# A change to a kernel

A Trainium2 kernel in raw Bass. Each change is traced through the code before it is run; then its result is given, and at the end why.

## The inputs

From the reference program:

~~~python
D_MODEL = 1024
BATCH = 1
SEQ = 1024
DEPTH = 1
DEC_BATCH = 8
DEC_SEQ = 1
PAST_LEN = 512
PAGE_SIZE = 128
D_MIX = D_MODEL
D_GROUP = D_MIX // 4
HEAD_DIM = D_GROUP // 4
H_FOX = D_GROUP // HEAD_DIM
H_NSA = D_GROUP // HEAD_DIM
G_NSA = 2
H_MEM = D_GROUP // HEAD_DIM
D_FOX = H_FOX * HEAD_DIM
D_NSA = H_NSA * HEAD_DIM
D_POOL = D_GROUP
D_MEMX = H_MEM * HEAD_DIM
KV_NSA = G_NSA * HEAD_DIM
POOL_WINDOWS = (2, 4, 8, 16)
N_POOL_GROUPS = len(POOL_WINDOWS)
POOL_GW = D_POOL // N_POOL_GROUPS
POOL_BUF = max(POOL_WINDOWS) - 1
N_MEM = 256
NSA_BLOCK = 64
NSA_TOPN = 16
NSA_WINDOW = 512
NSA_CMP_HID = 256
Q_BLOCK = 128
FGT_BIAS_MEAN = 3.0
RMS_EPS = 1e-6
NEG_INF = -1e30
FORCE_SCORE = 1e4
D_IN = 3 * D_FOX + H_FOX + D_NSA + 6 * KV_NSA + 3 * H_NSA + D_POOL + D_MEMX + D_MIX
kernel_name = "hymba_fox_nsa_pool_decoder_step"
F32 = jnp.float32
_drawn_inputs = setup_inputs
def setup_inputs(seed: int = 0) -> dict:
    key = jax.random.key(seed)
    k = jax.random.split(key, 24)
    n_pages = PAST_LEN // PAGE_SIZE
    n_used = DEC_BATCH * n_pages
    n_phys = n_used + max(1, n_used // 4)
    w_buf = min(NSA_WINDOW, PAST_LEN)
    def nrm(kk, shape, s=1.0):
        return s * jax.random.normal(kk, shape, F32)
    return {
        "x_prompt": nrm(k[0], (BATCH, SEQ, D_MODEL)),
        "x_sample": nrm(k[1], (DEC_BATCH, DEC_SEQ, D_MODEL)),
        "cache_fox_kv": nrm(k[2], (DEPTH, n_phys, PAGE_SIZE, 2, H_FOX, HEAD_DIM)),
        "cache_fox_lf": jax.nn.log_sigmoid(FGT_BIAS_MEAN + nrm(k[3], (DEPTH, n_phys, PAGE_SIZE, H_FOX))),
        "cache_nsa_kv": nrm(k[4], (DEPTH, n_phys, PAGE_SIZE, 4, G_NSA, HEAD_DIM)),
        "state_nsa_win": nrm(k[5], (DEPTH, DEC_BATCH, w_buf, 2, G_NSA, HEAD_DIM)),
        "state_pool": nrm(k[6], (DEPTH, DEC_BATCH, POOL_BUF, D_POOL)),
        "cache_mem_kv": nrm(k[7], (DEPTH, DEC_BATCH, N_MEM, 2, H_MEM, HEAD_DIM)),
        "page_table": jax.random.permutation(k[8], n_phys)[:n_used].reshape(DEC_BATCH, n_pages).astype(jnp.int32),
        "mem_prompt": nrm(k[9], (BATCH, N_MEM, D_MODEL)),
        "norm_g": 1.0 + nrm(k[10], (DEPTH, D_MODEL), 0.05),
        "w_in": nrm(k[11], (DEPTH, D_MODEL, D_IN), D_MODEL ** -0.5),
        "b_fgt": FGT_BIAS_MEAN + nrm(k[12], (DEPTH, H_FOX), 0.5),
        "nsa_pe": nrm(k[13], (DEPTH, 2, NSA_BLOCK, HEAD_DIM), 0.1),
        "nsa_w1": nrm(k[14], (DEPTH, 2, NSA_BLOCK * HEAD_DIM, NSA_CMP_HID), (NSA_BLOCK * HEAD_DIM) ** -0.5),
        "nsa_w2": nrm(k[15], (DEPTH, 2, NSA_CMP_HID, HEAD_DIM), (NSA_CMP_HID / 2.0) ** -0.5),
        "pool_w": nrm(k[16], (DEPTH, N_POOL_GROUPS, POOL_GW, POOL_GW), POOL_GW ** -0.5),
        "pool_scale": 1.0 + nrm(k[17], (DEPTH, D_POOL), 0.1),
        "w_mem_kv": nrm(k[18], (DEPTH, D_MODEL, 2 * D_MEMX), D_MODEL ** -0.5),
        "w_out": nrm(k[19], (DEPTH, D_MIX, D_MODEL), D_MIX ** -0.5),
        "final_g": 1.0 + nrm(k[20], (D_MODEL,), 0.05),
    }
def setup_inputs(seed=0):
    import zlib
    import numpy as np
    out = dict(_drawn_inputs(seed))
    spreads = {}
    factors = {'cache_fox_lf': 4.847, 'nsa_pe': 4.883}
    for name, (base, spread) in spreads.items():
        noise = np.random.default_rng([zlib.crc32(name.encode()), seed]).standard_normal(out[name].shape)
        drawn = base * np.exp(spread * noise) if base else spread * noise
        out[name] = jnp.asarray(drawn.astype(out[name].dtype))
    for name, factor in factors.items():
        out[name] = (out[name] * factor).astype(out[name].dtype)
    return out
~~~

## The kernel

This version passes the check below. Parts that the changes do not touch are left out, as marked.

~~~python
from contextlib import ExitStack
import concourse.bass as bass
from concourse import mybir
F32 = mybir.dt.float32
F32R = mybir.dt.float32r
BF16 = mybir.dt.bfloat16
I32 = mybir.dt.int32
ALU = mybir.AluOpType
ACT = mybir.ActivationFunctionType
AX = mybir.AxisListType
P = 128
D = 1024
KC = D // P
T = 1024
NB = 8
TT = T + NB
NQ = T // P
H = 4
DH = 64
# ... lines 20 to 26 left out
CH = TT // 3
# ... lines 28 to 37 left out
TILES = [("memq", 0, C_MEMQ), ("memq", 1, C_MEMQ + 128),
# ... lines 39 to 46 left out
AT = {(w, j): m for m, (w, j, _) in enumerate(TILES)}
DVE_TAKES = [sum(1 for w, _, _ in TILES[:m] if w not in ("z", "gate")) for m in range(NT + 1)]
# ... lines 49 to 52 left out
def attention_units():
    mem = [("mem", j, i2, 0, 4) for i2 in range(NQ // 2) for j in range(2)]
    fox = [("fox", j, i, 0, i + 1) for i in (3, 7, 6, 5, 4, 2, 1, 0) for j in range(2)]
    nsa = [("sel", j, i, 0, i + 1) for i in range(NQ) for j in range(2)]
    nsa += [("win", j, i, max(0, i - WIN_T), min(i, WIN_T) + 1) for i in range(NQ) for j in range(2)]
    return mem, fox, sorted(nsa, key=lambda u: (u[4] != 4, -u[4]))
MEM_U, FOX_U, NSA_U = attention_units()
UNITS = MEM_U + FOX_U + NSA_U
WIN_U = next(u for u in range(len(UNITS)) if UNITS[u][0] == "win" and UNITS[u][2] >= WIN_T)
NSA_0 = len(MEM_U) + len(FOX_U)
# ... lines 63 to 74 stand in the diff
         ("project", 3), ("pair", 2), ("pair", 3), ("take", 3), ("project", 4), ("natural", 3), ("take", 4),
         ("project", 5), ("natural", 4), ("take", 5), ("project", 6), ("pair", 4), ("pair", 5), ("take", 6),
         ("project", 7), ("natural", 6), ("take", 7), ("first", 0), ("natural", 7), ("project", 8), ("take", 8),
         ("attend", 0),
         ("chunk", 27), ("gates", 0), ("pair", 6), ("chunk", 28), ("chunk", 29), ("take", 9),
# ... lines 80 to 98 left out
O_AT = {"fox": 0, "mem": 2, "sel": 4, "win": 4, "pool": 6}
CHUNK = [0, 1, 6, 7, 2, 3, 4, 5]
Q_AT = {"mem": 2, "fox": 0, "sel": 0, "win": 0}
K_AT = {"mem": 6, "fox": 4, "sel": 4, "win": 6}
PHASE = [(0, len(MEM_U)), (len(MEM_U), len(MEM_U) + len(FOX_U)), (len(MEM_U) + len(FOX_U), len(UNITS))]
ZK = AT["z", 3]
KEY_SLOT = {(i, c): 2 * i + c for i in range(4) for c in range(2)}
def score_bank(u, e):
    if u in (PHASE[0][0], PHASE[1][0], PHASE[2][0]):
        return 4 + e
    if u == PHASE[2][0] + 1:
        return 3 + e
    return 2 * e + (u % 2 if UNITS[u][4] <= 4 else 0)
def prob_slot(u):
    return u % 2 * 2048
# ... lines 114 to 117 left out
def build(nc, x_p, x_s, c_fox, c_lf, c_nsa, st_win, st_pool, c_mem, ptab, mem_p, norm_g, w_in, b_f, pe_, w1,
# ... lines 119 to 121 left out
    with ExitStack() as ctx:
        def sb(name, shape, dt=F32):
            return ctx.enter_context(nc.sbuf_tensor(name, shape, dt))
# ... lines 125 to 127 left out
        def sem(name):
            return ctx.enter_context(nc.semaphore(name))
# ... lines 130 to 146 left out
        PPR = twin("PR", [P, 4 * 1024])
# ... lines 148 to 151 left out
        identr = sb("identr", [P, P], F32R)
        identb = sb("identb", [P, P], BF16)
# ... lines 154 to 161 left out
        fga = sb("fga", [P, NQ + 1, 16])
        bfb = sb("bfb", [P, H])
        stat = sb("stat", [P, 64])
# ... lines 165 to 186 left out
        XC = cs
        ptb = sb("ptb", [1, NB * NPG], I32)
        oTs = VS
        Z_COLS = [(j, slice(0, T)) for j in range(7)] + [(7, slice(0, CH)), (7, slice(CH, 2 * CH)), (7, slice(2 * CH, T))]
# ... lines 191 to 199 left out
        def sums_at(u):
            if UNITS[u][0] == "mem":
                return KW[:, u % 2 * 256:(u % 2 + 1) * 256], VW[:, 0:256]
            if UNITS[u][0] == "fox":
                return KW[:, u % 2 * P:(u % 2 + 1) * P], KW[:, 256:256 + P]
            return XT[:, u % 2 * P:(u % 2 + 1) * P], XT[:, 512:512 + P]
        def sums_twin(u):
            if UNITS[u][0] == "mem":
                return KWR[:, u % 2 * 256:(u % 2 + 1) * 256]
            return (KWR if UNITS[u][0] == "fox" else XTR)[:, u % 2 * P:(u % 2 + 1) * P]
        def item_dst(rows_x, rows_mem, i, half):
            k = slice(4 * half, 4 * half + 4)
            if i < 9:
                return rows_x[:, k, i * P:i * P + (NB if i == 8 else P)]
# ... lines 214 to 221 stand in the diff
        MASK = sb("MASK", [P, NB, H])
        SELM = sb("SELM", [P, 96])
        OACC = sb("OACC", [P, DH])
        peT = sb("peT", [P, 2 * NJ])
# ... lines 226 to 228 left out
        hh = HH[:, 0:KC * TT].rearrange("p (k t) -> p k t", k=KC)
        hl = HL[:, 0:KC * TT].rearrange("p (k t) -> p k t", k=KC)
# ... lines 231 to 250 left out
        HS = KW[:, 0:2 * R_ALL].rearrange("p (a r) -> p a r", a=2)
        PS = ctx.enter_context(nc.psum_tensor("PS", [P, 8, 512], F32))
        def bk(i):
            return PS[:, i, :]
# ... lines 255 to 261 stand in the diff
            return FT[:, :, R_PROMPT:R_ALL].rearrange("p j (g b n) -> p b g n j", g=2, b=NB)[:, n]
        def ft_prompt(par, g):
            return FT[par * DH:(par + 1) * DH, :, g * NCB:(g + 1) * NCB].rearrange("p j n -> p n j")
        def xt_pairs(par, g):
# ... lines 266 to 306 left out
        s_nm = sem("s_nm")
        s_P = sem("s_P")
        s_pT = sem("s_pT")
        s_cD = sem("s_cD")
# ... lines 311 to 316 stand in the diff
        s_fm = sem("s_fm")
        s_cst = sem("s_cst")
        s_pc = sem("s_pc")
        s_pb = sem("s_pb")
# ... lines 321 to 365 left out
        s_gate = sem("s_gate")
# ... lines 367 to 412 left out
        def _(pe):
            mm, tr = nc.tensor.matmul, nc.tensor.transpose
# ... lines 415 to 488 left out
            def project_part(m, c):
# ... lines 490 to 492 left out
                t = slice(c * CH, (c + 1) * CH)
# ... lines 494 to 497 left out
            def project_chunk(m, c):
# ... lines 499 to 502 left out
                t = slice(c * CH, (c + 1) * CH)
# ... lines 504 to 509 left out
            def natural(m):
# ... lines 511 to 515 left out
                for side, tiles in enumerate(halves):
                    out = spare_job(side, spare[side]) if spare else job_a() if side == 0 else job_d()
                    for n, t in enumerate(tiles):
                        if what == "memk":
                            last = tr(out[:, n * P:(n + 1) * P].bitcast(F32R), AUGR[:, 6 + TILES[m][1], t * P:(t + 1) * P],
                                      identr[:, :])
                        elif what == "foxk":
                            last = tr(out[:, n * P:(n + 1) * P].bitcast(F32R), AUGR[:, 4 + TILES[m][1], t * P:(t + 1) * P],
                                      identr[:, :])
                        elif what in ("ks", "kw"):
                            slot = {"ks": 4, "kw": 6}[what]
                            for a in range(2):
                                last = tr(out[:, n * P + a * DH:n * P + a * DH + DH].bitcast(F32R),
                                          AUGR[0:DH, slot + a, t * P:(t + 1) * P], identr[0:DH, 0:DH])
                        else:
                            last = tr(out[:, n * P:(n + 1) * P].bitcast(F32R), XTR[:, t * P:(t + 1) * P], identr[:, :])
                    last.then_inc(s_TA if side == 0 else s_TD, 1)
            def scores(u):
                what, j, i, k0, nk = UNITS[u]
                done = u - 2 if nk <= 4 and u and UNITS[u - 1][4] <= 4 else u - 1
                if done >= 0 and UNITS[done][0] == "mem":
                    pe.wait_ge(s_P, 2 * (done + 1))
# ... lines 538 to 540 left out
                if what == "mem":
                    for a in range(2):
                        for e in range(2):
                            r = slice(e * DH, (e + 1) * DH)
                            last = mm(bk(score_bank(u, e))[:, a * NMEM:(a + 1) * NMEM],
                                      q[r, (2 * i + a) * P:(2 * i + a + 1) * P], k[r, 0:NMEM], start=True, stop=True)
# ... lines 547 to 579 stand in the diff
                        v = {"fox": nat[:, t, 256 + h * DH:256 + (h + 1) * DH],
                             "mem": nat[:, t, 256 + h * DH:256 + (h + 1) * DH],
# ... lines 582 to 595 stand in the diff
                turn_p(u0)
                if u0 == 0:
                    taken(8)
                elif u0 == FOX_0:
                    taken(12)
                scores(u0 + 1)
                if u0 == NSA_0:
                    taken(20)
                for u in range(u0 + 2, u1 + 2):
                    if u < u1:
                        scores(u)
                    weigh_v(u - 2)
                    if u - 1 < u1:
                        turn_p(u - 1)
                pe.wait_ge(s_on, u1)
                pe.wait_ge(s_cA, even(G0[u1]))
                pe.wait_ge(s_cD, odd(G0[u1]))
            def pair_job(n, kind):
                out = job_a() if n % 2 == 0 else job_d()
                pe.wait_ge(s_pair[n], 64 * (kind + 1))
                for a in range(2):
                    q = 16 * kind + 2 * n + a
                    for g in range(2):
                        for r in range(2):
                            last = mm(out[r * DH:(r + 1) * DH, (2 * g + a) * P:(2 * g + a + 1) * P],
# ... lines 621 to 623 left out
            def pe_turn():
                pe.wait_ge(s_cst, 96)
                out = job_d()
                for kind in range(2):
                    last = tr(out[:, kind * NJ:(kind + 1) * NJ], pes[:, kind, :], ident[64:96, 64:96])
                last.then_inc(s_TD, 1)
            def compress(kind):
# ... lines 631 to 635 left out
                for c in range(8):
                    n = 8 * kind + c
                    pe.wait_ge(s_w1[n % 4], 16 * (n // 4 + 1))
                    for jj in range(4):
                        j = 4 * c + jj
                        for e in range(2):
                            last = mm(bk(3 * kind + e)[:, 0:R_ALL + 1], w1s[:, n % 4, jj, e * P:(e + 1) * P], FT[:, j, :],
# ... lines 643 to 703 left out
            def cmp_out(j):
# ... lines 705 to 707 left out
                for half in range(2):
                    out = job_a() if half == 0 else job_d()
                    p0 = (1536, 3328)[half]
# ... lines 711 to 740 left out
            def keys_t(b):
                for jn, (side, br, blocks) in enumerate(JOBS):
# ... lines 743 to 754 left out
                    for n, (pg, a) in enumerate(blocks):
                        at = br * 1024 + pg * width + a * P
# ... lines 757 to 796 left out
            def sample_values():
# ... lines 798 to 819 left out
                tr(out[0:NB * SCB, P:P + 32], XC[0:32, 16:16 + NB * SCB], ident[0:32, 0:32]).then_inc(s_TD, 1)
# ... lines 821 to 842 left out
            def values_new():
# ... lines 844 to 847 left out
                mm(PS[64:96, 6, 0:P], PTn[:, 64:96], VNEW[:, 5 * P:6 * P], start=True, stop=True).then_inc(s_vn, 1)
            def values_turn():
                pe.wait_ge(s_vt, 1)
                mm(bk(7)[0:DH, 0:96], OACC[:, :], SELM[:, :], start=True, stop=True).then_inc(s_vo, 1)
# ... lines 852 to 953 left out
        def _(act):
            act1 = nc.scalar.activation
            nA, own = [0], [0]
            def link(ins):
                own[0] += 1
                ins.then_inc(s_a, 1)
                act.wait_ge(s_a, own[0])
# ... lines 961 to 966 left out
            def copy(out, in_, scale=None):
                if scale is None:
                    return act1(out, in_, ACT.Copy)
                return act1(out, in_, ACT.Copy, scale=scale)
# ... lines 971 to 980 left out
            def hi(i):
                rows = NB if i == 8 else P
                for half in range(2):
                    act.wait_ge(s_itT, 2 * i + half + 1)
                    src = bk(6 + half).rearrange("p (k t) -> p k t", k=4)[:, :, 0:rows]
                    copy(item_dst(hh, mth, i, half), src).then_inc(s_hi, 1)
            def take(m):
                what, j, _ = TILES[m]
# ... lines 989 to 993 left out
                if what == "gate":
                    act.wait_ge(s_TD, mark["natural", 7][1])
                    copy(cut(XT[0:48, :]), PS[0:48, 3 * s:3 * s + 3, 0:CH]).then_inc(s_eva, 1)
                elif what == "z":
                    act1(cut(AUG[:, j, :]), PS[:, 3 * s:3 * s + 3, 0:CH], ACT.Silu).then_inc(s_eva, 1)
                elif what == "memk":
                    copy(AUG[0:DH, 6 + j, 0:NMEM], bk(3 * s)[0:DH, 0:NMEM]).then_inc(s_eva, 1)
                elif what == "memv":
# ... lines 1002 to 1004 left out
                    copy(XT[0:DH, 0:NMEM], bk(3 * s)[0:DH, 0:NMEM]).then_inc(s_eva, 1)
# ... lines 1006 to 1009 left out
                elif what in KNI:
                    slot = {"foxk": 4 + j, "ks": 4, "kw": 6}[what]
                    copy(KNs[:, KNI[what] + 2 * j, :], news)
                    if what != "foxk":
                        copy(cut(AUG[DH:P, slot, :]), src)
                    copy(cut(AUG[0:DH, slot, :]), src).then_inc(s_eva, 1)
                else:
                    copy(VS[0:DH, VSI[what, j], :], news)
                    if what == "pool":
                        copy(cut(PP[0:DH, j * 1056 + 15:j * 1056 + 15 + TT]), src).then_inc(s_eva, 1)
                    else:
                        xt_free(act, m, s_fta)
                        copy(cut(XT[0:DH, :]), src).then_inc(s_eva, 1)
            def gate_hi(t):
# ... lines 1024 to 1029 left out
                copy(part_of(TH, t), gated(t)).then_inc(s_gh, 1)
            def out_hi(j):
                act.wait_ge(s_wo[j], 16)
                copy(woh[:, :, j * P:(j + 1) * P], wo_raw(j)).then_inc(s_woh, 1)
# ... lines 1034 to 1040 left out
            def natural(m):
                what, j, _ = TILES[m]
# ... lines 1043 to 1045 left out
                dst, c = nat_place(what, j)
                copy(dst[:, 0:n, c:c + P], out[:, 0:n * P].rearrange("p (t c) -> p t c", c=P)).then_inc(s_fA, 1)
            def exps(u):
                for e in range(2):
                    act.wait_ge(s_nm, 2 * u + e + 1)
                    if u >= 2 and UNITS[u][0] == "mem":
                        act.wait_ge(s_pT, G0[u - 1])
                    c, nk = prob_slot(u) + e * 1024, UNITS[u][4]
                    if UNITS[u][0] == "mem":
                        for a in range(2):
                            k = 4 * (u % 4) + 2 * e + a
                            last = act1(PP[:, c + a * NMEM:c + (a + 1) * NMEM],
                                        bk(score_bank(u, e))[:, a * NMEM:(a + 1) * NMEM], ACT.Exp,
                                        bias=stat[:, k:k + 1], accum_out=stat[:, 16 + k:17 + k])
                    else:
                        k = 4 * (u % 4) + e
# ... lines 1062 to 1083 stand in the diff
                act.dma_start(dst, src).then_inc(s_cst, 16)
            act.dma_start(gbc, norm_g.partition_broadcast(P)).then_inc(s_gb, 16)
            const(bfb[:, :], b_f.partition_broadcast(P))
            const(pes[:, :, :], pe_[0].rearrange("k (j r) d -> j k (r d)", r=2))
# ... lines 1088 to 1092 left out
            for step, n in STEPS:
# ... lines 1094 to 1104 left out
                elif step == "pair" and n % 2 == 0:
# ... lines 1106 to 1108 left out
                    done(copy(ft_cols(n % 8), out.rearrange("p (g n j) -> p g n j", g=2, n=8)))
                elif step == "first":
                    exps(PHASE[n][0])
                elif step == "attend":
                    attend(*PHASE[n])
                elif step == "gates":
                    act.wait_ge(s_fgv, 1)
                    act1(fga[:, :, 0:H], fga[:, :, 0:H], ACT.Exp, scale=-1.0)
                    act1(fga[:, :, H:16], FG[:, :, H:16], ACT.Exp, scale=-1.0).then_inc(s_fga, 1)
                    act.wait_ge(s_fga, 1)
                    act1(fga[:, :, 0:H], fga[:, :, 0:H], ACT.Ln, bias=1.0).then_inc(s_fga, 1)
                elif step == "gather":
# ... lines 1121 to 1123 left out
                    for par in range(2):
                        last = copy(ft_prompt(par, 0), xt_pairs(par, 0))
                    last.then_inc(s_fta, 1)
                elif step == "compress":
                    act.wait_ge(s_w1u, 8 * (n + 1))
                    for a in range(2):
                        link(copy(peb[:, a:a + 1], bk(3 * n + a)[:, R_ALL:R_ALL + 1]))
# ... lines 1131 to 1210 left out
        def _(dve):
            v = nc.vector
            nD, own = [0], [0]
            def link(ins):
                own[0] += 1
                ins.then_inc(s_v, 1)
                dve.wait_ge(s_v, own[0])
# ... lines 1218 to 1223 left out
            def normalise(i):
# ... lines 1225 to 1232 left out
                v.scalar_tensor_tensor(out=xn[0:rows, i % 2, :], in0=xr[0:rows, i % 4, :],
                                       scalar=rms[0:rows, 16 + i:17 + i], in1=gbc[0:rows, :],
                                       op0=ALU.mult, op1=ALU.mult).then_inc(s_xn, 1)
# ... lines 1236 to 1242 left out
            def take(m):
                what, j, _ = TILES[m]
# ... lines 1245 to 1258 left out
                elif what in QNI:
                    v.tensor_scalar(QNs[:, QNI[what] + 2 * j + 1, :], news, SCALE, None, ALU.mult)
                    last = v.tensor_scalar(cut(AUG[DH:P, 2 + j if what == "memq" else j, :]), src,
                                           SCALE / SLOPES[2 * j + 1] if what == "nsaq" else SCALE, None, ALU.mult)
# ... lines 1263 to 1268 left out
                else:
                    v.tensor_copy(VS[DH:P, VSI[what, j], :], news)
                    if what == "pool":
# ... lines 1272 to 1274 left out
                        last = v.tensor_copy(cut(PP[DH:P, j * 1056 + 15:j * 1056 + 15 + TT]), src)
# ... lines 1276 to 1279 left out
            def natural(m):
                what, j, _ = TILES[m]
# ... lines 1282 to 1284 left out
                dst, c = nat_place(what, j)
                done(v.tensor_copy(dst[:, n:2 * n, c:c + P], out[:, 0:n * P].rearrange("p (t c) -> p t c", c=P)))
            def negmax(u):
                what, j, i, k0, nk = UNITS[u]
                dve.wait_ge(s_S, u + 1)
                if u >= 2 and what != "mem":
                    dve.wait_ge(s_pT, G0[u - 1])
                for e in range(2):
                    if what == "mem":
                        k = 4 * (u % 4) + 2 * e
                        v.tensor_reduce(stat[:, k:k + 2], bk(score_bank(u, e)).rearrange("p (a c) -> p a c", a=2), AX.X,
# ... lines 1296 to 1298 left out
                    c = prob_slot(u) + e * 1024
                    if what == "fox" and i != 3 and e == 0:
                        dve.wait_ge(s_fm, 2 * (u - FOX_0 - 1))
                    if what == "fox":
                        bias, scale = FORGET[2 * j + e][:, 0:nk * P], -1.0
                    else:
                        bias, scale = RAMP[:, T - nk * P:T], -SLOPES[2 * j + e]
                    out, src = PP[:, c:c + nk * P], flat(score_bank(u, e), nk)
                    if what == "win" and k0 + WIN_T == UNITS[u][2]:
                        out, src, bias = (out.rearrange("p (t c) -> p t c", c=P), src.rearrange("p (t c) -> p t c", c=P),
                                          RAMPW)
                    v.tensor_tensor_reduce(out, src, bias, scale, 3e38, ALU.add, ALU.min,
                                           stat[:, k:k + 1]).then_inc(s_nm, 1)
            def spread_sums(u):
                what, j, i, _, _ = UNITS[u]
                n = 4 if what == "mem" else 2
# ... lines 1315 to 1331 stand in the diff
                what, j, i, _, _ = UNITS[u]
                w = 2 * P if what == "mem" else P
# ... lines 1334 to 1344 stand in the diff
                        dve.wait_ge(s_nst, 64)
                        link(v.tensor_copy(RAMPW, RAMP[:, T - (WIN_T + 1) * P:T].rearrange("p (t c) -> p t c", c=P)))
                        link(v.tensor_tensor(RAMPW[:, 0, :], RAMPW[:, 0, :], m_win[:, :], ALU.add))
                    if u0 + 1 < u < u1:
                        negmax(u)
                    if u0 <= u - 1 < u1:
# ... lines 1351 to 1362 stand in the diff
                        norm(u - 2)
                    if u0 <= u - 1 < u1 and wide:
                        spread_sums(u - 1)
            def pool_mean(j):
# ... lines 1367 to 1370 left out
                A, B = NAT[:, 2048:2048 + 15 + T], PP[:, 2112:2112 + 15 + T]
                n = 15 + T
                def add(out, a, lo_, shift, rows=slice(0, P)):
                    link(v.tensor_tensor(out[rows, lo_:n], a[rows, lo_:n], a[rows, lo_ - shift:n - shift], ALU.add))
                add(A, U, 1, 1)
                if j == 0:
                    add(B, A, 3, 2, slice(DH, P))
                    parts = ((0, A, 2), (1, B, 4))
                else:
                    add(B, A, 3, 2)
                    add(A, B, 7, 4)
                    add(B, A, 15, 8, slice(DH, P))
                    parts = ((0, A, 8), (1, B, 16))
                for a, S_, w in parts:
                    r = slice(a * DH, (a + 1) * DH)
                    v.scalar_tensor_tensor(out=POOLD[r, j, 16:T], in0=S_[r, 31:n], scalar=1.0 / w, in1=U[r, 31:n],
                                           op0=ALU.mult, op1=ALU.subtract)
                    link(v.tensor_tensor(POOLD[r, j, 0:16], S_[r, 15:31], rcnt[r, j, :], ALU.mult))
                    last = v.tensor_tensor(POOLD[r, j, 0:16], POOLD[r, j, 0:16], U[r, 15:31], ALU.subtract)
                last.then_inc(s_pd, 1)
            def sample_outputs():
                dve.wait_ge(s_vo, 1)
                src = bk(7)[0:DH, 0:96].rearrange("p (g o a b) -> p g o a b", g=3, o=2, a=2)
                for o in range(2):
                    r = slice(o * DH, (o + 1) * DH)
# ... lines 1396 to 1398 left out
            def gate_product(n):
# ... lines 1400 to 1408 left out
                if j == O_AT["sel"]:
# ... lines 1410 to 1413 left out
                v.tensor_tensor(oT[:, j, c], oT[:, j, c], AUG[:, j, c], ALU.mult).then_inc(s_zo, 1)
# ... lines 1415 to 1424 left out
            for step, n in STEPS:
# ... lines 1426 to 1455 left out
                elif step == "gates":
# ... lines 1457 to 1464 left out
                    v.scalar_tensor_tensor(out=fga[:, :, 0:H], in0=lf[:, :, :], scalar=-1.0, in1=lf[:, :, :],
                                           op0=ALU.mult, op1=ALU.max).then_inc(s_fgv, 1)
# ... lines 1467 to 1470 left out
                    v.reciprocal(fga[:, :, H:16], fga[:, :, H:16]).then_inc(s_gate, 1)
                    dve.wait_ge(s_gate, 1)
# ... lines 1473 to 1482 left out
                elif step == "forget":
                    out = job(SPARE["forget", n][1])
                    ini = 0.0 if n == 0 else OB[0:H, 511:512]
                    v.tensor_tensor_scan(OB[0:H, n * 512:(n + 1) * 512], onesc[0:H, 0:1].to_broadcast([H, 512]),
                                         out[0:H, :], ini, ALU.mult, ALU.subtract).then_inc(s_fD, 1)
# ... lines 1488 to 1509 left out
                elif step == "cmp_scores":
# ... lines 1511 to 1535 left out
                    v.tensor_tensor(PP[:, 2048:3072].rearrange("p (q n) -> p q n", n=32)[:, :, 0:NCB], E3,
                                    cs[:, 64:96].unsqueeze(2).to_broadcast([P, 32, NCB]), ALU.mult).then_inc(s_cm, 1)
# ... lines 1538 to 1542 left out
                    done(v.tensor_copy(oT[:, O_AT["sel"] + n, 512:1024], out))
# ... lines 1544 to 1608 left out
                elif step == "sample_values":
# ... lines 1610 to 1640 left out
                    v.tensor_tensor(XC[0:32, 16:80].rearrange("p (b n) -> p b n", b=NB),
                                    E8[0:32, :].unsqueeze(2).to_broadcast([32, NB, SCB]),
                                    XC[0:32, 8:16].unsqueeze(1).to_broadcast([32, NB, SCB]), ALU.mult).then_inc(s_px, 1)
# ... lines 1644 to 1665 left out
                elif step == "mix":
                    def sample_pair(p):
                        dve.wait_ge(s_vr, 8 * (p + 1))
                        tmp = VTMP.rearrange("p (q d) -> p q d", d=DH)
                        v.tensor_tensor(tmp, bk(6 + p % 2).rearrange("p (q d) -> p q d", d=DH),
                                        MASK[:, 2 * p:2 * p + 2, :].rearrange("p b h -> p (b h)").unsqueeze(2)
                                        .to_broadcast([P, 8, DH]), ALU.mult).then_inc(s_ve, 1)
                        dve.wait_ge(s_ve, p + 1)
                        part = OACC if p == 0 else XC[:, 0:DH]
# ... lines 1675 to 1686 left out
                    def final(t):
# ... lines 1688 to 1693 left out
                        v.scalar_tensor_tensor(out=y1, in0=y1, scalar=rms[0:rows, 16 + t:17 + t], in1=gf[0:rows, :],
                                               op0=ALU.mult, op1=ALU.mult).then_inc(s_yo, 1)
                    for t in range(NQ + 1):
                        if t in (1, 3, 5):
                            sample_pair(t // 2)
                        if t == 7:
# ... lines 1700 to 1702 left out
                            v.tensor_tensor(gg, oTs[:, :, :], AUG[:, :, T:TT], ALU.mult).then_inc(s_g, 1)
# ... lines 1704 to 1725 left out
        def _(pool):
            g = nc.gpsimd
            own = [0]
            def link(ins):
                own[0] += 1
                ins.then_inc(s_pb, 1)
                pool.wait_ge(s_pb, own[0])
# ... lines 1733 to 1739 left out
            def split(s, landed, hi_, lo_, count):
                pool.wait_ge(s_w[s], landed)
                g.tensor_tensor(hi_, WR[:, s, :, :], ones, ALU.mult).then_inc(s_wcp, 1)
# ... lines 1743 to 1760 left out
            g.tensor_tensor(WH[:, 0, :, 32:48], WL[:, 0, :, 0:16].bitcast(F32), ones[:, :, 0:16], ALU.mult).then_inc(s_gw, 1)
# ... lines 1762 to 1770 left out
            link(g.tensor_copy(identb[:, :], ident[:, :]))
# ... lines 1772 to 1783 left out
            for br in range(4):
                r = slice(32 * br, 32 * br + 32)
# ... lines 1786 to 1792 left out
            for h in range(H):
                last = g.tensor_scalar(CB[:, h, :], CB[:, h, :], SLOPES[h], None, ALU.mult)
# ... lines 1795 to 1799 left out
            for u in range(FOX_0 + 2, NSA_0):
                _, j, i, _, _ = UNITS[u]
# ... lines 1802 to 1808 left out
                    g.tensor_tensor(last_block, last_block, m_diag[:, :], ALU.add).then_inc(s_fm, 1)
            pool.wait_ge(s_proj, 14)
            split(1, 16 * 8, WH[:, 1, :, :], WL[:, 1, :, :], 16)
            with pool.Fori(8, 11) as it:
# ... lines 1813 to 1825 stand in the diff
                split_pair(it)
            pool.wait_ge(s_proj, NT - 2)
            split(0, 16 * (NT // 2 + 1), WH[:, 0, :, :], WL[:, 0, :, :], NT)
        @block.sync
        def _(sp):
# ... lines 1831 to 1838 left out
            def load_w(m):
                if m >= 2:
                    sp.wait_ge(s_split, m - 1)
                if m == AT["gate", 0]:
                    for dst, c, sem_ in ((slice(0, H), C_F, s_w[m % 2]), (slice(H, 16), C_G, s_wg)):
                        sp.dma_start(WR[:, m % 2, :, dst],
                                     win[:, c:c + dst.stop - dst.start].rearrange("(k p) c -> p k c", p=P)).then_inc(sem_, 16)
                    return
                what, _, c = TILES[m]
# ... lines 1848 to 1851 left out
            def load_pair(q):
# ... lines 1853 to 1855 left out
                if q == 12:
                    sp.wait_ge(s_on, PHASE[0][1])
# ... lines 1858 to 1872 left out
            def store_nat(dst, what):
                sp.dma_start(dst, what).then_inc(s_nst, 16)
# ... lines 1875 to 1917 left out
            sp.wait_ge(s_on, PHASE[1][1])
# ... lines 1919 to 1958 left out
            sp.wait_ge(s_on, len(UNITS))
# ... lines 1960 to 1968 left out
            for dst, c in ((GC[32:64, 0:1], 1), (GC[64:96, 0:1], 2), (GC[0:32, 1:2], 0)):
                sp.dma_start(dst, fga[0:NB, NQ, H + c:16:3]).then_inc(s_sd, 16)
# ... lines 1971 to 1974 left out
            def load_kv(b, br, kv, pn, slots, sems):
                if br in (0, 1):
                    for pg in range(NPG):
                        if br == 0:
                            dst = slots[0][:, pg * 256:(pg + 1) * 256]
                            src = c_fox[0, bass.ds(pn[pg], 1), :, kv, :, :].rearrange("o t h d -> (o t) (h d)")
                        else:
                            dst = slots[1][:, pg * P:(pg + 1) * P]
                            src = c_nsa[0, bass.ds(pn[pg], 1), :, 2 + kv, :, :].rearrange("o t g d -> (o t) (g d)")
                        sp.dma_start(dst, src).then_inc(sems[br], 16)
# ... lines 1985 to 2093 left out
def kernel(**inputs):
# ... lines 2095 to 2099 left out
    for name in _INS:
        a = np.ascontiguousarray(inputs[name])
        arrays[f"in_{name}"] = a
        args.append(nc.dram_tensor(f"in_{name}", a.shape, mybir.dt.from_np(a.dtype), kind="ExternalInput").ap())
    for i, shape in enumerate(_OUTS):
        args.append(nc.dram_tensor(f"out_{i}", shape, F32, kind="ExternalOutput").ap())
# ... lines 2106 to 2108 left out
~~~

## The check

Each version is built for the chip and then run in the instruction-level simulator with its race detector on. The run must end, and the outputs must be finite and agree with the reference within bounds. A version can fail by a data race, a semaphore race, a deadlock, NaN or inf, wrong values, a read of memory that it has not written, or a refusal by the build. The simulator fills memory that was never written with NaN and refuses most reads of bytes that still belong to an earlier tile. The race detector takes semaphore waits and drains, with what follows from them, as order. Queue order serves between TensorE's matmuls and transposes, except in the row-tile case below; on another engine it does not order a compute instruction's write after an earlier compute instruction's read, whatever the distance. It also counts as data races, when nothing orders them, two engines on one PSUM bank and 32-partition quadrant, reads included; two matmuls from different row tiles of one tiling mode into one bank and quadrant; and two Pool instructions in which different Q7 cores both read or both write the same 16 partitions, the cores being counted from each operand's start partition. A wait on an engine's compute instruction covers its earlier compute instructions. Most reads of SBUF or PSUM bytes last written under another tensor's name are refused, padding included.

## Change 1, to the kernel above

~~~diff
--- before.py
+++ after.py
@@ -63,12 +63,22 @@
 FOX_0 = len(MEM_U)
 G0 = [0]
 for _u in UNITS:
-    G0.append(G0[-1] + 2 * ((_u[4] + 3) // 4))
+    G0.append(G0[-1] + max(2, (2 * _u[4] + 3) // 4))
 def groups(u):
-    nk = UNITS[u][4]
-    cuts = (0, nk) if nk <= 4 else (0, (nk + 1) // 2, nk)
-    parts = [(e, c, d - c) for e in range(2) for c, d in zip(cuts, cuts[1:])]
-    return [(G0[u] + n, *part) for n, part in enumerate(parts)]
+    n, blocks = G0[u + 1] - G0[u], 2 * UNITS[u][4]
+    cuts = [(blocks * k + n - 1) // n for k in range(n + 1)]
+    return [(G0[u] + k, cuts[k], cuts[k + 1] - cuts[k]) for k in range(n)]
+def phase_of(u):
+    return next((a, b) for a, b in PHASE if a <= u < b)
+def turn_bank(u, g):
+    return 4 + (g - G0[u] + (u == NSA_0)) % 3
+def value_bank(u):
+    two = range(u, min(u + 2, phase_of(u)[1]))
+    return 7 if any(UNITS[w][4] > 4 for w in two) else 6 + (u - phase_of(u)[0]) % 2
+def bank_used(u, bank):
+    return max((w + 1 for w in range(phase_of(u)[0], u) if value_bank(w) == bank), default=0)
+def key_parts(nk):
+    return [(0, 3, 1), (3, 2, 1)] if nk == 5 else [(c, min(4, nk - c), 0) for c in range(0, nk, 4)]
 STEPS = [("item", 0), ("item", 1), ("item", 2), ("item", 3), ("part", 0), ("item", 4), ("item", 5), ("part", 1),
          ("item", 6), ("part", 2), ("item", 7), ("part", 3), ("item", 8), ("part", 4), ("item", 9), ("take", 0),
          ("part", 5), ("item", 10), ("take", 1), ("project", 2), ("pe", 0), ("pair", 0), ("pair", 1), ("take", 2),
@@ -214,8 +224,8 @@
             return rows_mem[:, k, (i - 9) * P:(i - 8) * P]
         def gated_part(u):
             return XT[:, 640 + u % 3 * P:640 + (u % 3 + 1) * P]
-        def turned_p(u, e, b, n):
-            c = (0 if UNITS[u][0] == "mem" else 2 * TT) + e * 1024 + b * P
+        def turned_p(u, f, n):
+            c = (0 if UNITS[u][0] == "mem" else 2 * TT) + f * P
             return AUG[:, 0:4, :].rearrange("p s t -> p (s t)")[:, c:c + n * P]
         GS = sb("GS", [48, 16])
         MH = sb("MH", [P, H])
@@ -255,7 +265,8 @@
         def flat(b0, blocks):
             if blocks <= 4:
                 return bk(b0)[:, 0:blocks * P]
-            return PS[:, b0:b0 + 2, :].rearrange("p a c -> p (a c)")[:, 0:blocks * P]
+            skip = key_parts(blocks)[0][2]
+            return PS[:, b0:b0 + 2, :].rearrange("p a c -> p (a c)")[:, skip * P:(skip + blocks) * P]
         gf = NAT[:, 2048:3072]
         XN8 = XC[:, 80:88]
         def ft_cols(n):
@@ -311,6 +322,7 @@
         s_cA = sem("s_cA")
         s_pv = sem("s_pv")
         s_rb = sem("s_rb")
+        s_rc = sem("s_rc")
         s_rt = sem("s_rt")
         s_on = sem("s_on")
         s_oa = sem("s_oa")
@@ -547,33 +559,40 @@
                     last.then_inc(s_S, 1)
                     return
                 masks = {nk - 1: m_diag} if what == "fox" and i == 3 else {}
-                parts = [(c, min(4, nk - c), e) for c in range(0, nk, 4) for e in range(2)]
-                inside = {c: [b for b in masks if c <= b < c + 4] for c in range(0, nk, 4)}
-                for c, n, e in parts:
-                    r = slice(e * DH, (e + 1) * DH)
-                    last = mm(bk(score_bank(u, e) + c // 4)[:, 0:n * P], q[r, i * P:(i + 1) * P],
+                parts = [(c, n, skip, e) for c, n, skip in key_parts(nk) for e in range(2)]
+                inside = {c: [b for b in masks if c <= b < c + n] for c, n, _, _ in parts}
+                for c, n, skip, e in parts:
+                    r, at = slice(e * DH, (e + 1) * DH), (skip + c) % 4 * P
+                    last = mm(bk(score_bank(u, e) + (skip + c) // 4)[:, at:at + n * P], q[r, i * P:(i + 1) * P],
                               k[r, (k0 + c) * P:(k0 + c + n) * P], start=True, stop=not inside[c])
-                for c, n, e in parts:
+                for c, n, skip, e in parts:
                     for b in inside[c]:
-                        last = mm(bk(score_bank(u, e) + c // 4)[:, (b - c) * P:(b - c + 1) * P], identb[:, :],
+                        at = (skip + b) % 4 * P
+                        last = mm(bk(score_bank(u, e) + (skip + b) // 4)[:, at:at + P], identb[:, :],
                                   masks[b][:, :], start=False, stop=(b == inside[c][-1]))
                 last.then_inc(s_S, 1)
             def turn_p(u):
-                pe.wait_ge(s_P, 2 * (u + 1))
-                for g, e, c, n in groups(u):
-                    if g >= 3:
+                nk = UNITS[u][4]
+                for g, f0, n in groups(u):
+                    if g - G0[u] == 3:
                         pe.wait_ge(s_cA if g % 2 else s_cD, even(g - 2) if g % 2 else odd(g - 2))
-                    for b in range(c, c + n):
-                        p0 = prob_slot(u) + e * 1024 + b * P
-                        last = tr(bk(4 + g % 3)[:, (b - c) * P:(b - c + 1) * P].bitcast(F32R), PPR[:, p0:p0 + P], identr[:, :])
+                    if bank_used(u, turn_bank(u, g)):
+                        pe.wait_ge(s_on, bank_used(u, turn_bank(u, g)))
+                    for f in range(f0, f0 + n):
+                        if f % nk == 0:
+                            pe.wait_ge(s_P, 2 * u + 1 + f // nk)
+                        p0 = prob_slot(u) + f // nk * 1024 + f % nk * P
+                        last = tr(bk(turn_bank(u, g))[:, (f - f0) * P:(f - f0 + 1) * P].bitcast(F32R), PPR[:, p0:p0 + P],
+                                  identr[:, :])
                     last.then_inc(s_pT, 1)
             def weigh_v(u):
                 what, j, i, k0, nk = UNITS[u]
                 pe.wait_ge(s_cA, even(G0[u + 1]))
                 pe.wait_ge(s_cD, odd(G0[u + 1]))
-                if u:
-                    pe.wait_ge(s_on, u)
+                if bank_used(u, value_bank(u)):
+                    pe.wait_ge(s_on, bank_used(u, value_bank(u)))
                 wide = 2 if what == "mem" else 1
+                bank = value_bank(u)
                 for b in range(2 if what == "mem" else nk):
                     for e in range(2):
                         h, t = 2 * j + e, k0 + b
@@ -582,14 +601,14 @@
                              "sel": nat[:, t, 384 + j * DH:384 + (j + 1) * DH],
                              "win": vw[:, t, j * DH:(j + 1) * DH]}[what]
                         if what == "mem":
-                            p_ = turned_p(u, e, 0, 4).rearrange("p (a t c) -> p t a c", a=2, t=2)[:, b]
+                            p_ = turned_p(u, 4 * e, 4).rearrange("p (a t c) -> p t a c", a=2, t=2)[:, b]
                         else:
-                            p_ = turned_p(u, e, b, 1)
-                        mm(bk(7)[e * DH:(e + 1) * DH, 0:wide * P], v, p_, start=(b == 0),
+                            p_ = turned_p(u, nk * e + b, 1)
+                        mm(bk(bank)[e * DH:(e + 1) * DH, 0:wide * P], v, p_, start=(b == 0),
                            stop=(b == (1 if what == "mem" else nk - 1)))
                 pe.wait_ge(s_rb, u + 1)
                 for a in range(wide):
-                    last = tr(bk(7)[:, (2 + a) * P:(3 + a) * P].bitcast(F32R), sums_twin(u)[:, a * P:(a + 1) * P], identr[:, :])
+                    last = tr(bk(bank)[:, (2 + a) * P:(3 + a) * P].bitcast(F32R), sums_twin(u)[:, a * P:(a + 1) * P], identr[:, :])
                 last.then_inc(s_pv, 1)
             def attend(u0, u1):
                 jobs_taken()
@@ -1062,22 +1081,29 @@
                         last = act1(PP[:, c:c + nk * P], PP[:, c:c + nk * P], ACT.Exp, bias=stat[:, k:k + 1],
                                     scale=-1.0, accum_out=stat[:, 16 + k:17 + k])
                     last.then_inc(s_P, 1)
+            def take_sums(u):
+                w = 2 * P if UNITS[u][0] == "mem" else P
+                act.wait_ge(s_pv, u + 1)
+                if u:
+                    act.wait_ge(s_on, u)
+                copy(sums_at(u)[1][:, 0:w], bk(value_bank(u))[:, 2 * P:2 * P + w]).then_inc(s_rt, 1)
             def attend(u0, u1):
                 for u in range(u0, u1 + 2):
                     wide = u < u1 and (UNITS[u][4] > 4 or u == u0 + 1)
                     if u0 < u < u1 and not wide:
                         exps(u)
-                    if u - 2 >= u0:
-                        w = 2 * P if UNITS[u - 2][0] == "mem" else P
-                        act.wait_ge(s_pv, u - 1)
-                        copy(sums_at(u - 2)[1][:, 0:w], bk(7)[:, 2 * P:2 * P + w]).then_inc(s_rt, 1)
+                    late = u0 <= u - 1 < u1 and G0[u - 1] % 2 == 0
+                    if u - 2 >= u0 and not late:
+                        take_sums(u - 2)
                     if u0 <= u - 1 < u1:
-                        for g, e, c, n in groups(u - 1):
+                        for g, f, n in groups(u - 1):
                             if g % 2 == 0:
                                 act.wait_ge(s_pT, g + 1)
                                 if u - 2 >= u0:
                                     act.wait_ge(s_pv, u - 1)
-                                copy(turned_p(u - 1, e, c, n), bk(4 + g % 3)[:, 0:n * P]).then_inc(s_cA, 1)
+                                copy(turned_p(u - 1, f, n), bk(turn_bank(u - 1, g))[:, 0:n * P]).then_inc(s_cA, 1)
+                                if u - 2 >= u0 and late and g == G0[u - 1]:
+                                    take_sums(u - 2)
                     if u0 < u < u1 and wide:
                         exps(u)
             def const(dst, src):
@@ -1315,17 +1341,17 @@
                 k = 4 * (u % 4)
                 r = stat[:, 32 + k:32 + k + n]
                 dve.wait_ge(s_P, 2 * (u + 1))
-                if u >= 2:
+                if 2 <= u < NSA_0:
                     dve.wait_ge(s_pv, u - 1)
+                if u >= NSA_0:
+                    v.reciprocal(r, stat[:, 16 + k:16 + k + n]).then_inc(s_rc, 1)
+                    return
                 link(v.reciprocal(r, stat[:, 16 + k:16 + k + n]))
                 if what == "mem":
                     v.tensor_copy(sums_at(u)[0].rearrange("p (a e d) -> p e a d", a=2, e=2),
                                   r.rearrange("p (e a) -> p e a", e=2).unsqueeze(3)
                                   .to_broadcast([P, 2, 2, DH])).then_inc(s_rb, 1)
                     return
-                if what != "fox":
-                    g = H + 6 * j + (1 if what == "sel" else 2)
-                    link(v.tensor_tensor(r, r, fga[:, i, g:g + 4:3], ALU.mult))
                 v.tensor_copy(sums_at(u)[0].rearrange("p (e d) -> p e d", e=2),
                               r.unsqueeze(2).to_broadcast([P, 2, DH])).then_inc(s_rb, 1)
             def norm(u):
@@ -1334,11 +1360,11 @@
                 dst = oT[:, O_AT[what] + j, i * w:(i + 1) * w]
                 dve.wait_ge(s_rt, u + 1)
                 if what in ("mem", "fox"):
-                    v.tensor_tensor(dst, bk(7)[:, 0:w], sums_at(u)[1], ALU.mult).then_inc(s_on, 1)
+                    v.tensor_tensor(dst, bk(value_bank(u))[:, 0:w], sums_at(u)[1], ALU.mult).then_inc(s_on, 1)
                     return
                 if u - 3 >= NSA_0:
                     dve.wait_ge(s_oa, u - 2 - NSA_0)
-                v.tensor_tensor(gated_part(u), bk(7)[:, 0:P], sums_at(u)[1], ALU.mult).then_inc(s_on, 1)
+                v.tensor_tensor(gated_part(u), bk(value_bank(u))[:, 0:P], sums_at(u)[1], ALU.mult).then_inc(s_on, 1)
             def attend(u0, u1):
                 for u in range(u0, u1 + 2):
                     if u == WIN_U:
@@ -1351,12 +1377,12 @@
                         wide = UNITS[u - 1][4] > 4
                         if not wide:
                             spread_sums(u - 1)
-                        for g, e, c, n in groups(u - 1):
+                        for g, f, n in groups(u - 1):
                             if g % 2:
                                 dve.wait_ge(s_pT, g + 1)
                                 if u - 2 >= u0:
                                     dve.wait_ge(s_pv, u - 1)
-                                v.tensor_copy(turned_p(u - 1, e, c, n), bk(4 + g % 3)[:, 0:n * P]).then_inc(s_cD, 1)
+                                v.tensor_copy(turned_p(u - 1, f, n), bk(turn_bank(u - 1, g))[:, 0:n * P]).then_inc(s_cD, 1)
                     if u == u0 + 1:
                         negmax(u)
                     if u - 2 >= u0:
@@ -1813,13 +1839,28 @@
                 split_pair(it)
             pool.wait_ge(s_proj, 21)
             split(0, 16 * 12, WH[:, 0, :, :], WL[:, 0, :, :], 23)
-            for u in range(NSA_0, len(UNITS)):
+            def gate_spread(u):
+                what, j, i, _, _ = UNITS[u]
+                at, k = H + 6 * j + (1 if what == "sel" else 2), 32 + 4 * (u % 4)
+                pool.wait_ge(s_rc, u - NSA_0 + 1)
+                if u - 2 >= NSA_0:
+                    pool.wait_ge(s_pv, u - 1)
+                g.tensor_tensor(sums_at(u)[0].rearrange("p (e d) -> p e d", e=2),
+                                fga[:, i, at:at + 4:3].unsqueeze(2).to_broadcast([P, 2, DH]),
+                                stat[:, k:k + 2].unsqueeze(2).to_broadcast([P, 2, DH]), ALU.mult).then_inc(s_rb, 1)
+            def add_part(u):
                 what, j, i, _, _ = UNITS[u]
                 dst = oT[:, O_AT[what] + j, i * P:(i + 1) * P]
                 pool.wait_ge(s_on, u + 1)
                 if u > NSA_0:
                     pool.wait_ge(s_oa, u - NSA_0)
                 g.tensor_tensor(dst, dst, gated_part(u), ALU.add).then_inc(s_oa, 1)
+            pool.wait_ge(s_gate, 1)
+            for u in range(NSA_0, len(UNITS) + 1):
+                if u < len(UNITS):
+                    gate_spread(u)
+                if u > NSA_0:
+                    add_part(u - 1)
             pool.wait_ge(s_proj, 22)
             split(1, 16 * 12, WH[:, 1, :, :], WL[:, 1, :, :], 24)
             with pool.Fori(12, NT // 2) as it:
~~~

### Trace

1. The hunks in diff order.
 - Top: new `G0`, `groups`, and the helpers `phase_of`, `turn_bank`, `value_bank`, `bank_used`, `key_parts`.
 - `turned_p`: takes a flat block index into `AUG`.
 - `flat`: skips one block where `blocks == 5`.
 - New semaphore `s_rc`.
 - `scores`: new cuts for nk = 5.
 - `turn_p`: per-half `s_P` waits, `turn_bank`, an `s_on` wait.
 - `weigh_v`: PSUM bank 6 or 7 in place of 7.
 - ACT: `take_sums`, reordered in `attend`.
 - DVE: `spread_sums` stops after the reciprocal for NSA; `norm` and the copies use the new banks.
 - Pool: `gate_spread` writes `XT` and increments `s_rb`; `add_part` trails by one unit.

2. `groups`. For nk = 4, n = max(2, 11//4) = 2 and the cuts are 0, 4, 8, so group 0 holds all of e = 0 and group 1 all of e = 1. For nk = 5, n = 13//4 = 3 and the cuts are 0, 4, 7, 10. For nk = 7, n = 4 and the cuts are 0, 4, 7, 11, 14. For nk = 1, n = 2 and the cuts are 0, 1, 2. No group exceeds four blocks, so each fits a 512-column bank.

3. `key_parts(5)` gives (0,3,1) and (3,2,1). The first part lands at columns 128 to 511 of the first bank, the second at columns 0 to 255 of the next. `flat` starts at block 1 and runs five blocks, which is the same range. For nk = 8 the parts are (0,4,0) and (4,4,0). The indices agree.

4. Is a turn bank rewritten before its copy has been read? `weigh_v(u-2)` precedes `turn_p(u-1)` and waits on `s_cA` and `s_cD` up to `G0[u-1]`, so all copies of unit u-2 are done. Within a unit, the fourth group reuses the first bank and waits for the copy of g-3: for odd g, `even(g - 2)` on `s_cA`. The parity of g-3 is opposite to that of g, so this closes.

5. Do value bank 6 and turn bank 6 meet? Narrow units turn into banks 4 and 5, and a unit that is wide or followed by a wide one uses value bank 7. A wide unit's third group goes to bank 6 after `bank_used(u, 6)` has been waited for on `s_on`. `NSA_0` turns into banks 5 and 6 and is itself weighed into 6 only after its copies. That closes too.

6. `gate_spread`. Its operands are `fga`, `stat` and `XT`, all SBUF, so Pool may use them. It waits for `s_rc`, which follows the reciprocal, and for `s_pv >= u - 1` before it reuses the `sums_at` slot of u-2. `pool.wait_ge(s_gate, 1)` comes after the `fga` reciprocal. The `stat` slot turns over every four units, and the `s_rb` → `s_pv` → `s_rt` → `s_on` chain keeps it live long enough.

7. `turn_p` dropped `pe.wait_ge(s_P, 2 * (u + 1))` at its head. In its place stands `if f % nk == 0: pe.wait_ge(s_P, 2 * u + 1 + f // nk)`. For nk = 4, group 0 needs only 2u+1, the exp of e = 0. The question is whether the removed wait also guarded the score banks.

8. The score banks of the phase heads. Units 0 and `FOX_0` score into 4+e and turn group 0 into bank 4, which holds e = 0. The exp of e = 0 waits `s_nm >= 2u+1`, so that bank has been read. Group 1, in bank 5, waits for 2u+2. These are safe.

9. Unit `NSA_0` also scores into banks 4 and 5, but `turn_bank` gives 4 + (0 + 1) % 3 = 5 for its group 0. Bank 5 holds the e = 1 scores. `exps` waits `s_nm >= 2u+1` before its first half, so `s_P = 2u+1` says nothing of the DVE's e = 1 read. Whether `jobs_taken()` orders it depends on lines left out, so this case stays open.

10. Unit u = `NSA_0 + 1`. The sort puts the nk = 4 units first, so nk = 4. `score_bank` returns `3 + e`, which puts e = 0 in bank 3 and e = 1 in bank 4. `turn_bank(u, G0[u])` is 4 + 0 % 3 = 4. Group 0 therefore transposes into bank 4, on all 128 partitions, after `s_P >= 2u+1` only.

11. Who still reads bank 4? In `negmax(u)` the DVE runs `v.tensor_tensor_reduce(out, src, ...)` for e = 0, then for e = 1 with `src` in bank 4, incrementing `s_nm` to 2u+1 and then 2u+2. ACT's exp of e = 0 needs 2u+1, works in `PP`, and raises `s_P` to 2u+1. Nothing on that path waits for the e = 1 reduce.

12. Can another PE wait carry that order? Before `turn_p(NSA_0+1)` come `scores(NSA_0+2)` and `weigh_v(NSA_0)`.
 - `weigh_v` waits on `s_cA` and `s_cD` for the copies of `NSA_0`. In the DVE loop at u = u0+1 those copies come before `if u == u0 + 1: negmax(u)`, and ACT's copies come before its wide-position `exps`.
 - Its `s_rb` wait reaches Pool, then `s_rc` from `spread_sums(NSA_0)`, again earlier than that `negmax`.
 - `bank_used(NSA_0, 6)` is 0.
 - `scores(NSA_0+2)` has `done = u - 2`, which is `NSA_0`; the non-mem wait itself is in lines left out, but its index is that unit.
 - `turn_p` adds nothing: `bank_used(u, 4)` is 0 and g - G0[u] is 0.

 So nothing printed orders the PE write after the DVE read.

13. The consequence. TensorE writes bank 4 while VectorE may be reading it, in all four quadrants, and the transposes would replace scores not yet reduced. The Trainium skill's PSUM page states that a TensorE write and a VectorE read in one bank and quadrant at once collide, and that the hardware does not arbitrate. An exp that usually outlasts the reduce is timing, not order.

14. Weighing. The group arithmetic, the value banks and the Pool gating close. The `NSA_0 + 1` turn into bank 4 rests on printed lines and is unordered on every schedule; `NSA_0` itself is a possible earlier instance of the same kind. The race detector is expected to report the PE write against the DVE read in PSUM before any output is compared.

Verdict before the run: it fails with a data race (chance of passing: 8 in 100).

### Result

The version failed with a data race.

~~~text
PsumBankConflict: PSUM bank conflict (core 0): PE WRITE(PS) and the earlier DVE READ(PS) both use PSUM bank 4, partitions 0-31, and nothing orders them: the earlier instruction is DVE instruction #340 and engine PE is only synchronized with DVE instructions through #339.
Prior Instruction I-7214 : DVE TENSOR_TENSOR_REDUCE_ADD_MIN out=[dt.float32@PP_set+3072:[[4096, 128], [1, 512]], dt.float32@stat_set+5:[[64, 128], [1, 1]]] in=[dt.float32@PS_set+2048:[[4096, 128], [1, 512]], dt.float32@OB_set+8704:[[9248, 128], [1, 512]], 300000000000000000000000000000000000000, -0.00390625] isa_opcode=174 verify=True op_name=TENSOR_TENSOR_REDUCE_ADD_MIN rd1_en=True subdim=0 shape=CustomDveShape.TTSS imm2=0.0 row=1 perf_max=0 stateful=False 
Current Instruction I-2835 :  PE Matmult wait:S[s_P]>=51 out=[dt.float32r@PS_set+2048:[[4096, 128], [1, 128]]] in=[dt.float32r@identr_set:[[128, 128], [1, 128]], dt.float32r@PR_set+2048:[[4096, 128], [1, 128]]] start_tensor_calc=True stop_tensor_calc=True is_transpose=True tile_size=(128, 128) tile_position=(0, 0) 
~~~

## Trying a fix

Steps 10 to 12 found it: `s_P >= 51` is 2u+1 for u = 25 = `NSA_0 + 1`; the message's bank 4 read is DVE #340, the e = 1 reduce. Step 9's case, `NSA_0` into bank 5, is the same slip, so both need `s_P` at 2u+2.

~~~diff
--- before.py
+++ after.py
@@ -574,4 +574,6 @@
             def turn_p(u):
                 nk = UNITS[u][4]
+                if u - NSA_0 in (0, 1):
+                    pe.wait_ge(s_P, 2 * (u + 1))
                 for g, f0, n in groups(u):
                     if g - G0[u] == 3:
~~~

The last exp waits for `s_nm` at 2u+2, so the restored wait orders both transposes after both reduces. ACT and DVE reach those exps without needing `turn_p(u)`, so no deadlock is expected. All other units keep the half-by-half waits, and the new banks, groups and Pool work stay. The main risk is a second race that the first one hid, in the bank 6 turns or in the Pool writes to `XT`; the printed waits appear to close both. Chance of passing: 85 in 100.

The patched version passed the check.

The run confirms that waiting for both exps before the first turn removes the conflict; the patched version was not run on a chip. The patch cures the fault, and gives up the half-by-half start in `NSA_0 + 1`. "both need `s_P` at 2u+2" guesses at left-out lines for `NSA_0`: the failing run passed that earlier turn unreported. A wait for `s_nm` at 2u+2, beside the split wait, would be narrower, since it asks for the reduce and not for the second exp; it was not run.

## Why change 1 failed

Before the change, `pe.wait_ge(s_P, 2 * (u + 1))` at the head of `turn_p` ordered the turn after the e = 1 reduce. The deciding rule stands in the check and in the Trainium skill's PSUM page: two engines must not meet on one bank and quadrant.

That page says the hardware does not arbitrate and raises an error, so a chip is exposed whenever the two overlap; early transposes would also overwrite unread scores. Not run on a chip.

The trace in hindsight. The forecast was right. Steps 10 to 12 decided it and hold: bank 4 for both the e = 1 scores and the first turned group, then the other PE waits shown to end before that reduce.

Step 9 rested on left-out lines. The run reached unit 25 without reporting unit 24, so that unit was likely ordered by code not printed. The repair's condition `u - NSA_0 in (0, 1)` covers it as well, so the patched version does not depend on that doubt. Step 12 also leaned on an unprinted wait in `scores`, though its printed index `done` is 24. The remark in step 13 that the exp usually outlasts the reduce is a guess about timing.

To carry over. When one wait for a whole unit is split into waits per half, list every bank that the unit's other half still occupies, for the exceptional first units of a phase too. Then check whether the first half's destination is one of them. If it is, and the two share a 32-partition quadrant, some wait must still order the write after the other half's last access to that bank by another engine.
